# A change to a kernel

A Trainium2 kernel in raw Bass. Each change is traced through the code before it is run; then its result is given, and at the end why.

## The inputs

From the reference program:

~~~python
D_MODEL = 1024
BATCH = 1
SEQ = 512
DEPTH = 1
CHUNK = 64
Q_BLOCK = 128
NORM_EPS = 1e-6
MLA_HEADS = 8
MLA_Q_RANK = 384
MLA_KV_RANK = 256
MLA_NOPE = 64
MLA_ROPE = 32
MLA_QK_DIM = MLA_NOPE + MLA_ROPE
MLA_V = 64
ROPE_THETA = 10000.0
FOX_HEADS = 8
FOX_HEAD_DIM = 64
FOX_WIDTH = FOX_HEADS * FOX_HEAD_DIM
SSM_HEADS = 16
SSM_HEAD_DIM = 64
SSM_INNER = SSM_HEADS * SSM_HEAD_DIM
SSM_GROUPS = 2
SSM_STATE = 128
SSM_CONV = 4
SSM_XBC = SSM_INNER + 2 * SSM_GROUPS * SSM_STATE
D_FF = 2816
FFN_CONV = 3
N_BRANCH = 3
MLA_OUT = MLA_HEADS * MLA_V
MLA_IN = MLA_Q_RANK + MLA_KV_RANK + MLA_ROPE
FOX_IN = 3 * FOX_WIDTH + FOX_HEADS
SSM_IN = SSM_INNER + SSM_XBC + SSM_HEADS
GATE_IN = N_BRANCH * D_MODEL
D_IN = MLA_IN + FOX_IN + SSM_IN + GATE_IN
PLE_DIM = 256
BRANCH_WIDTH = D_MODEL // 2
N_BRANCH_2 = 4
SG_BLOCK = 128
SG_GROUPS = 4
SG_WIDTH = BRANCH_WIDTH
GLA_HEADS = 4
GLA_DK = 64
GLA_DV = BRANCH_WIDTH // GLA_HEADS
GLA_RANK = 16
GLA_TAU = 16.0
ATT_HEADS = 8
ATT_BAND = 9
def setup_inputs(seed=0):
    out = dict(first_inputs(seed))
    for name, value in second_inputs(seed + 1).items():
        if name != "x":
            out[name + "_2"] = value
    return out
def setup_inputs(seed=0):
    import zlib
    import numpy as np
    out = dict(_drawn_inputs(seed))
    spreads = {}
    factors = {'norm_mix_g': 3.041,
     'b_gate': 8.0,
     'mla_q_norm_g': 8.0,
     'mla_kv_norm_g': 8.0,
     'mla_q_gain': 8.0,
     'mla_k_gain': 8.0,
     'fox_q_gain': 8.0,
     'fox_k_gain': 8.0,
     'ssm_conv_b': 22.78,
     'ssm_D': 180.979,
     'ssm_norm_g': 20.242,
     'norm_ffn_g': 3.566,
     'ffn_conv_b': 7.219,
     'sg_ln_g_2': 42.073,
     'sg_ln_b_2': 172.765,
     'gla_b_a_2': 5.881,
     'gla_norm_g_2': 37.459,
     'conv_dw_b_2': 19.132,
     'conv_ln_g_2': 145.233,
     'conv_ln_b_2': 200.0,
     'b_gate_2': 29.6,
     'norm3_g_2': 200.0,
     'b_ple_gate_2': 200.0,
     'norm1_g_2': 2.783,
     'sg_b_2': 29.363,
     'gla_w_a2_2': 3.502,
     'att_rel_bias_2': 24.466,
     'norm2_g_2': 8.0,
     'p_2': 8.0,
     'w_ple_gate_2': 8.0,
     'w_ple_2': 8.0}
    for name, (base, spread) in spreads.items():
        noise = np.random.default_rng([zlib.crc32(name.encode()), seed]).standard_normal(out[name].shape)
        drawn = base * np.exp(spread * noise) if base else spread * noise
        out[name] = __import__('jax').numpy.asarray(drawn.astype(out[name].dtype))
    for name, factor in factors.items():
        out[name] = (out[name] * factor).astype(out[name].dtype)
    return out
~~~

## The kernel

This version passes the check below. Parts that the changes do not touch are left out, as marked.

~~~python
from contextlib import ExitStack
import numpy as np
import concourse.bass as bass
from concourse import mybir
F32 = mybir.dt.float32
F32R = mybir.dt.float32r
I32 = mybir.dt.int32
ALU = mybir.AluOpType
ACT = mybir.ActivationFunctionType
AX = mybir.AxisListType.X
P = 128
EPS = 1e-6
NEG = -1e30
STOP = None
KEEP = {"scores": 16, "weights": 4, "mix": 8, "state": 8, "chunk": 8}
STAGES = ["init", "norm1", "mla", "fox", "ssm", "gates1", "wout1", "ffn1a", "down1a", "ffn1b", "down1b",
          "convin", "band", "sgu", "gla", "gates2", "wout2", "ff2a", "down2a", "ff2b", "down2b", "ple"]
def build(nc, A, out):
    S, DM = A["x"].shape[1:]
    NT = S // P
    KT = DM // P
# ... lines 22 to 24 left out
    HEADS = 8
    HD = 64
    SH = A["ssm_D"].shape[1]
# ... lines 28 to 32 left out
    RING = 3
# ... lines 34 to 39 left out
    with ExitStack() as ctx:
# ... lines 41 to 59 left out
        W = sb("W", [P, RING, SLAB])
# ... lines 61 to 67 left out
        mask = sb("mask", [P, S])
# ... lines 69 to 80 left out
        posf = sb("posf", [P, NT])
        hb = sb("hb", [P, 8])
        drow = sb("drow", [P, SH])
# ... lines 84 to 89 stand in the diff
            n = int(np.prod(shape))
            v = (arena if area is None else area)[:, off:off + n]
            if len(shape) == 1:
                return v
            names = "abcd"[:len(shape)]
            return v.rearrange(f"p ({' '.join(names)}) -> p {' '.join(names)}",
                               **{c: s for c, s in zip(names, shape)})
        def bc(ap, shape):
            return ap.to_broadcast(shape)
# ... lines 99 to 129 left out
        mask_ready = sem("mask_ready")
# ... lines 131 to 159 left out
        rel_in = sem("rel_in")
        rel_tab = sem("rel_tab")
        rel_out = sem("rel_out")
        rel_tiles = sem("rel_tiles")
# ... lines 164 to 174 left out
        conv_scaled = sem("conv_scaled")
        conv_root_ready = sem("conv_root_ready")
        xw_ready = sem("xw_ready")
# ... lines 178 to 184 stand in the diff
            start = place[-1][1] + place[-1][2] if place else 0
            if start // P != (start + n - 1) // P:
                start = (start // P + 1) * P
# ... lines 188 to 199 left out
        param("norm1", krows("norm1_g_2"), KT)
# ... lines 201 to 223 left out
        stage_slabs = []
        XN, JUNK = 16384, 20480
# ... lines 226 to 231 stand in the diff
        def use(eng, name):
            eng.wait_ge(pe_done, R[name] + 1)
            return ps[R[name] % NB]
        def freed(ins, name):
            ins.then_inc(bank_free[R[name] % NB], 1)
# ... lines 237 to 240 left out
        SSQ = {0: 0, "ssm": 4, 1: 8, 2: 12, 3: 16, 4: 20, "final": 24}
        block = ctx.enter_context(nc.Block())
        @block.tensor
        def _(pe):
# ... lines 245 to 267 left out
            def gemm_f(name, w, kt, c0, tiles, src, n0=0):
                for c in range(tiles):
                    b = bank((name, n0 + c))
                    for k in range(kt):
                        sl = slice(c0 + c * P, c0 + (c + 1) * P)
                        mm = product(b[:, :], [x[:, k, sl] for x in w], src(k), k == 0, k == kt - 1)
                    mm.then_inc(pe_done, 1)
            def gemm_t(name, w, kt, c0, n, src, half=0):
                for t in range(NT):
                    b = bank((name, t, half))
                    for k in range(kt):
                        mm = product(b[:, 0:n], src(k, t), [x[:, k, c0:c0 + n] for x in w], k == 0, k == kt - 1)
                    mm.then_inc(pe_done, 1)
            def gemm_t_long(name, full, c0, src, half=0, k0=0, kn=None):
# ... lines 282 to 284 left out
                for ks in starts:
# ... lines 286 to 289 left out
                    for t in range(NT):
                        for k in range(kt):
                            mm = product(banks[t][:, :], src(ks + k, t), [x[:, k, :] for x in w],
# ... lines 293 to 327 left out
            def attention(tag, nth, before, lhs, rhs, v, p, pts, o, beside_scores=None):
# ... lines 329 to 362 left out
                for k in range(4):
                    b = bank((tag, "OT", k))
# ... lines 365 to 367 left out
            def turn_heads(tag, which, src, d):
                for h in range(HEADS):
                    b = bank((tag, which, h))
                    for t in range(NT):
                        tr = pe.transpose(b[0:d, t * P:(t + 1) * P], src[:, t, h, 0:d], ident[:, :])
# ... lines 373 to 377 left out
            def pe_mla():
# ... lines 379 to 419 left out
                turn_heads("mla", "QT", at(7168, NT, HEADS, DQ), DQ)
                pe.wait_ge(heads_ready, 2)
                turn_heads("mla", "KT", at(10240, NT, HEADS, DQ), DQ)
# ... lines 423 to 436 left out
                attention("mla", 0, ("mla", "KT", HEADS - 1), lambda h, t: QT[0:DQ, h, t * P:(t + 1) * P],
                          lambda h, n: KT_[0:DQ, h, 0:n],
                          at(13312, NT, 512), at(2048, 4, S), at(4096, 3, S), at(23552, NT, 512), beside_scores)
            def pe_fox():
                pe.wait_ge(heads_ready, 3)
                turn_heads("fox", "QT", beside(0, NT, HEADS, 66), 66)
# ... lines 443 to 448 left out
            def pe_ssm():
# ... lines 450 to 454 left out
                def turn_conv(c):
                    pe.wait_ge(act_ready, c + 1)
                    b = bank(("xtok", c))
                    src = acc[:, c % 2, :] if c < 8 else at(16384, 4, S)[:, c - 8, :]
# ... lines 459 to 476 left out
                SS = at(19456, S)
# ... lines 478 to 551 left out
            def pe_gates(tag, names):
                ys = pair(8192, 8)
                for n, (gate, br, kt) in enumerate(names):
                    for cc in range(2):
# ... lines 556 to 563 left out
                        def src(k, k0=k0):
# ... lines 565 to 584 left out
            def pe_wout(tag, name, need):
# ... lines 586 to 588 left out
                def src(k, t):
# ... lines 590 to 595 left out
            def pe_down(tag, name, k0, kn, need):
# ... lines 597 to 599 left out
                def src(k, t):
# ... lines 601 to 604 left out
                for half in range(2):
                    gemm_t_long(tag, full, 512 * half, src, half, k0, kn)
# ... lines 607 to 612 left out
            def pe_band():
                for i, name in enumerate(("aq", "ak")):
# ... lines 615 to 624 left out
                attention("band", 2, ("av", NT - 1, 0), lambda h, t: QT[part(h), h // 2, t * P:(t + 1) * P],
# ... lines 626 to 715 left out
            def column_sums(name, src):
                b = bank(name)
                for k in range(4):
                    mm = pe.matmul(b[:, :], ones[:, :], src[:, k, :], start=(k == 0), stop=(k == 3))
# ... lines 720 to 746 left out
            program = {
                "init": pe_init, "norm1": lambda: norm("n1", 0), "mla": pe_mla, "fox": pe_fox,
                "ssm": pe_ssm, "gates1": pe_gates1,
                "wout1": lambda: (pe_wout("wo1", "w_out", 8), norm("n2", 1)), "ffn1a": lambda: pe_ffn1(0, FA),
                "down1a": lambda: pe_down("dn1a", "ffn_w_down", 0, FA, FA), "ffn1b": lambda: pe_ffn1(FA, FT),
                "down1b": lambda: (pe_down("dn1b", "ffn_w_down", FA, FT - FA, FT), norm("n3", 2)),
                "convin": pe_convin, "band": pe_band, "sgu": pe_sgu, "gla": pe_gla, "gates2": pe_gates2,
# ... lines 754 to 757 left out
            for s in stages:
                program[s]()
# ... lines 760 to 762 left out
        def _(sp):
# ... lines 764 to 777 left out
            for i, (kt, cols, pieces) in enumerate(slabs):
# ... lines 779 to 782 left out
                dst = W[:, i % RING, 0:kt * cols].rearrange("p (k n) -> p k n", k=kt)
                c = 0
                for ap in pieces:
                    n = cols // len(pieces)
                    sp.dma_start(dst[:, :, c:c + n], ap).then_inc(slab_in[i % RING], 16)
                    c += n
            if STOP is None:
                dst = out[0].rearrange("(t p) d -> p t d", p=P)
                for t in range(NT):
                    sp.wait_ge(x_ready, NT + t + 1)
                    sp.dma_start(dst[:, t, :], X[:, t, :]).then_inc(out_done, 16)
# ... lines 794 to 800 left out
        def _(pool):
            chain = [0]
            def link(ins):
                chain[0] += 1
                ins.then_inc(pool_chain, 1)
                pool.wait_ge(pool_chain, chain[0])
            def chunk_mask():
                link(pool.memset(mask[:, :], 0.0))
                pool.memset(mask[0:64, S - 64:S], -NEG).then_inc(mask_ready, 1)
            def pool_fox():
                link(pool.memset(mask[:, :], 0.0))
                pool.affine_select(out=mask[:, S - P:S], in_=mask[:, S - P:S], compare_op=ALU.is_ge, fill=-NEG,
# ... lines 813 to 818 stand in the diff
                link(pool.memset(ones[:, :], 1.0))
                link(pool.affine_select(out=tri[:, :], in_=ones[:, :], compare_op=ALU.is_ge, fill=0.0,
                                        base=0, pattern=[[1, P]], channel_multiplier=-1))
                chunk_mask()
# ... lines 823 to 826 left out
            def pool_ssm():
# ... lines 828 to 837 left out
                for t in range(NT):
                    x = xt[:, t, :]
                    if t < NT - 1:
                        if t > 0:
                            use(pool, ("up", t - 1, 1))
                        pool.tensor_tensor(hv(xw), hv(x), bc(TS[:, t, 64:64 + SH].unsqueeze(2), HQ), ALU.mult)\
# ... lines 844 to 847 left out
                    pool.tensor_tensor(hv(x), hv(x), bc(drow[:, :].unsqueeze(2), HQ), ALU.mult).then_inc(xd_ready, 1)
            def pool_ffn1():
                pool.memset(at(12288, 4, 516)[:, :, 0:2], 0.0).then_inc(pool_zero, 1)
# ... lines 851 to 857 stand in the diff
                pool.wait_ge(glu_ready, 1)
                pool.tensor_scalar(y, glu[:, 0:S], pcol("dw_w", 3), pcol("dw_b", 3), ALU.mult, ALU.add)\
                    .then_inc(pool_taps, 1)
# ... lines 861 to 867 left out
                pool_add(y, tmp, TAPS - 1)
            def pool_add(y, tmp, j):
                pool.wait_ge(pool_prods, j)
# ... lines 871 to 886 stand in the diff
                if s == "band":
                    pool.drain().then_inc(gpsimd_end, 2)
                    pool_conv()
# ... lines 890 to 895 left out
        def _(act):
# ... lines 897 to 899 left out
            def split(upto):
                while made[0] < min(upto + 1, len(slabs)):
# ... lines 902 to 904 left out
                    act.activation(WH[:, j % RING, 0:n], W[:, j % RING, 0:n], ACT.Copy).then_inc(slab_hi, 1)
# ... lines 906 to 909 left out
            def link(ins):
                chain[0] += 1
                ins.then_inc(act_chain, 1)
                act.wait_ge(act_chain, chain[0])
# ... lines 914 to 929 left out
            def act_norm(n, gain, tag=None):
# ... lines 931 to 944 left out
                for k in range(KT):
                    b = use(act, (f"n{n + 1}", k))
                    act.activation(HH[:, k, :], b[:, :], ACT.Copy, scale=pcol(gain, k)).then_inc(hi_ready, 1)
            def attention(tag, nth, p, pts, dst, beside_scores=None):
                N = HEADS * NT
                base = N * nth
                for s in range(N + LAG_T):
                    if s < N:
                        n = (s % NT + 1) * P
                        taken(act, (tag, "S", s))
                        act.activation(p[:, s % 4, 0:n], p[:, s % 4, 0:n], ACT.Exp, bias=rowneg[:, s:s + 1],
                                       scale=-1.0, accum_out=rowsum[:, s:s + 1]).then_inc(probs_ready, 1)
# ... lines 957 to 959 left out
                    if 0 <= i < N:
                        n = (i % NT + 1) * P
                        b = use(act, (tag, "PT", i))
                        if i >= 3:
                            use(act, (tag, "O", i - 3))
# ... lines 965 to 971 stand in the diff
                    freed(act.activation(dst[0:d, h, :], b[0:d, :], ACT.Copy, scale=gq[0:d, gcol:gcol + 1]), (tag, which, h))
            def act_mla():
                cg, sq = split_at(2048, 5, S), at(15360, 5, S)
                for i in range(5):
                    b = result(("c", i))
                    act.activation(sq[:, i, :], b[:, :], ACT.Square).then_inc(squares_in, 1)
                    act.activation(cg[:, i, :], b[:, :], ACT.Copy,
                                   scale=pcol("q_g", i) if i < 3 else pcol("kv_g", i - 3)).then_inc(hi_ready, 1)
                b = result(("c", 5))
                freed(act.activation(at(1024, S)[0:ROPE, :], b[0:ROPE, :], ACT.Copy), ("c", 5))
# ... lines 982 to 995 left out
                for half in range(2):
                    for t in range(NT):
# ... lines 998 to 1000 left out
                        act.activation(K[:, t, hs, 0:NOPE], bv[:, :, 0:NOPE], ACT.Copy, scale=stat[:, 4 + t:5 + t])
                        freed(act.activation(V[:, t, hs, :], bv[:, :, NOPE:P], ACT.Copy, scale=stat[:, 4 + t:5 + t]), ("ukv", t, half))
# ... lines 1003 to 1009 left out
                for t in range(NT):
                    b = result(("fq", t, 0))
                    freed(act.activation(Qa[:, t, :, 0:HD], b[:, :].rearrange("p (h d) -> p h d", h=HEADS), ACT.Copy), ("fq", t, 0))
# ... lines 1013 to 1017 left out
                act_turn("mla", "QT", at(15360, HEADS, S), DQ, 0)
                act_turn("mla", "KT", at(19456, HEADS, S), DQ, 1)
# ... lines 1020 to 1023 left out
                def beside_scores(s):
                    if s == FK_AT:
                        split(slab_of["fk", 0, 0])
                        for t in range(NT):
                            b = result(("fk", t, 0))
                            freed(act.activation(Ka[:, t, :, 0:HD], b[:, :].rearrange("p (h d) -> p h d", h=HEADS), ACT.Copy), ("fk", t, 0))
# ... lines 1030 to 1040 left out
                    elif s == FV_AT:
                        split(slab_of["fv", 0, 0])
                        for t in range(NT):
                            b = result(("fv", t, 0))
                            freed(act.activation(V2[:, t, :], b[:, :], ACT.Copy), ("fv", t, 0))
                attention("mla", 0, at(2048, 4, S), at(4096, 3, S), at(0, 4, S), beside_scores)
            def softplus(v, a, ps_in, bias, scale, name):
                freed(act.activation(v, ps_in, ACT.Identity, bias=bias, scale=scale), name)
                taken(act, name)
                link(act.activation(a, v, ACT.Abs))
                link(act.activation(a, a, ACT.Exp, scale=-1.0))
                act.activation(a, a, ACT.Ln, bias=1.0).then_inc(soft_ready, 1)
            def act_fox():
                act_turn("fox", "QT", at(15360, HEADS, S), 66, 2)
                act_turn("fox", "KT", at(19456, HEADS, S), 66, 3)
                attention("fox", 1, at(4096, 4, S), at(11328, 3, S), at(2048, 4, S))
            def act_ssm():
# ... lines 1058 to 1064 left out
                def silu(c):
                    act.wait_ge(acc_ready, c + 1)
                    dst = acc[:, c % 2, :] if c < 8 else BC[:, c - 8, :]
                    act.activation(dst, acc[:, c % 2, :], ACT.Silu).then_inc(act_ready, 1)
                for c in range(12):
# ... lines 1070 to 1072 left out
                    freed(act.activation(raw[:, c % 2, 3:3 + S], b[:, :], ACT.Copy), ("xbc", c))
# ... lines 1074 to 1081 left out
                SS = at(19456, S)
# ... lines 1083 to 1085 left out
                for t in range(NT):
                    tok = slice(t * P, (t + 1) * P)
                    act.activation(w[:, tok], SS[0:SH, tok], ACT.Exp, scale=-1.0,
                                   bias=SS[0:SH, (t + 1) * P - 1:(t + 1) * P])
# ... lines 1090 to 1100 left out
                def scale(t):
                    act.wait_ge(ssm_rs, t + 1)
                    act.activation(xt[:, t, :], xt[:, t, :], ACT.Copy, scale=stat[:, t:t + 1]).then_inc(yn_ready, 1)
                for t in range(NT):
# ... lines 1105 to 1108 left out
                    if t > 0:
                        scale(t - 1)
# ... lines 1111 to 1113 left out
                scale(NT - 1)
            def act_gates(tag, kts, bname, sums):
# ... lines 1116 to 1118 left out
                for n, kt in enumerate(kts):
# ... lines 1120 to 1123 left out
                    for k in range(kt):
                        act.activation(ys[:, k0 + k, :], at(y0 + k * S, S), ACT.Copy).then_inc(hi_ready, 1)
                    y0 += kt * S
                    for cc in range(2):
                        for c in range(4):
# ... lines 1129 to 1132 left out
                            freed(act.activation(G[:, (i // 4) % 2, c, :], b[:, :], ACT.Sigmoid,
                                                 bias=pcol(bname, n * KT + cc * 4 + c)), ((tag, "g", n, cc), c))
                            i += 1
                        if n == len(kts) - 1:
                            for c in range(4):
# ... lines 1138 to 1140 left out
                                act.activation(mg[:, k, :], MG[:, k, :], ACT.Copy).then_inc(hi_ready, 1)
# ... lines 1142 to 1144 left out
            def act_ffn1(i0, i1):
# ... lines 1146 to 1151 left out
                def high(i):
                    act.wait_ge(prod_ready, i + 1)
                    act.activation(hh[:, i - i0, :], p[:, i % 2, :], ACT.Copy).then_inc(hi_ready, 1)
                for i in range(i0, i1 + 2):
                    if i < i1:
                        for c in range(2):
# ... lines 1158 to 1160 left out
                            freed(act.activation(raw[:, i % 2, c, 2:2 + S], b[:, :], ACT.Copy), (("up", i), c))
# ... lines 1162 to 1164 left out
                        high(i - 2)
            def act_band():
                QT, KT_, V = at(8192, 4, S), at(10240, 4, S), at(12288, NT, 512)
# ... lines 1168 to 1174 stand in the diff
                attention("band", 2, at(18432, 4, S), at(0, 3, S), at(4096, 4, S))
            def act_gla():
                act.dma_start(at(25344, 256)[0:16, :], A["gla_w_a2_2"][0]).then_inc(load_in, 16)
                b = result(("gasm", 0))
                freed(act.activation(at(22528, S)[0:16, :], b[0:16, :], ACT.Copy), ("gasm", 0))
                qz, kd = at(8192, 4, S), at(10240, 2, S)
                act.wait_ge(pool_zero, 6)
                for c in range(2):
                    b = result(("gqk", c))
                    for j in range(2):
                        rs = slice(64 * j, 64 * j + 64)
                        ins = act.activation(qz[rs, 2 * c + j, :], b[rs, :], ACT.Copy, scale=64 ** -0.5)
# ... lines 1187 to 1189 left out
                for c in range(2):
                    b = result(("gqk", 2 + c))
                    freed(act.activation(kd[:, c, :], b[:, :], ACT.Copy), ("gqk", 2 + c))
                lv, la = at(20480, 2, S), at(21504, 2, S)
                act.wait_ge(gate_bias_ready, 1)
                for c in range(2):
                    b = use(act, ("la", c))
                    freed(act.activation(lv[:, c, :], b[:, :], ACT.Identity, bias=stat2[:, c:c + 1], scale=-1.0), ("la", c))
                    taken(act, ("la", c))
                    link(act.activation(la[:, c, :], lv[:, c, :], ACT.Abs))
                    link(act.activation(la[:, c, :], la[:, c, :], ACT.Exp, scale=-1.0))
                    act.activation(la[:, c, :], la[:, c, :], ACT.Ln, bias=1.0).then_inc(soft_ready, 1)
# ... lines 1202 to 1205 left out
                for t in range(NT):
                    b = result(("gv", t, 0))
                    freed(act.activation(v[:, t, :], b[:, :], ACT.Copy), ("gv", t, 0))
                cum, ke = at(22528, 2, S), at(23552, 2, S)
                act.wait_ge(decay_sums_ready, 1)
                for c in range(2):
                    for j in range(8):
                        act.activation(ke[:, c, j * 64:(j + 1) * 64], cum[:, c, j * 64:(j + 1) * 64], ACT.Exp,
                                       scale=-1.0, bias=cum[:, c, j * 64 + 63:j * 64 + 64])
# ... lines 1215 to 1220 left out
                for t in range(NT):
                    b = use(act, ("go", t))
                    act.activation(at(10240, NT, 512)[:, t, :], b[:, :], ACT.Square)
                    freed(act.activation(at(22528, NT, 512)[:, t, :], b[:, :], ACT.Copy), ("go", t))
                    root(stat[:, 4 * t:4 * t + 4])
                dst = at(2048, 4, S)
                for k in range(4):
                    b = use(act, ("goT", k))
                    freed(act.activation(dst[:, k, :], b[:, :], ACT.Copy, scale=pcol("gla_g", k)), ("goT", k))
# ... lines 1230 to 1254 left out
            def act_conv_out():
                y = at(CONV, 4, S)
                for c in range(4):
                    act.wait_ge(conv_scaled, c + 1)
                    act.activation(y[:, c, :], y[:, c, :], ACT.Silu, scale=pcol("cl_g", c),
                                   bias=pcol("cl_b", c)).then_inc(conf_out, 1)
# ... lines 1261 to 1273 left out
            def act_ple():
# ... lines 1275 to 1280 left out
                for i in range(8):
                    if i == 4:
                        for k in range(2):
                            b = use(act, ("pT", k))
                            act.activation(pt[:, k, :], b[:, :], ACT.Copy).then_inc(hi_ready, 1)
# ... lines 1286 to 1291 left out
            program = {
                "init": act_init, "norm1": lambda: act_norm(0, "mix_g"), "mla": act_mla, "fox": act_fox,
                "ssm": act_ssm, "gates1": lambda: act_gates("G1", (4, 4, 8), "b_gate", 0),
                "wout1": lambda: act_norm(1, "ffn_g", "wo1"),
                "ffn1a": lambda: act_ffn1(0, FA),
                "down1a": lambda: act_only_splits("dn1a"), "ffn1b": lambda: act_ffn1(FA, FT),
                "down1b": lambda: act_norm(2, "norm1", "dn1b"), "convin": act_convin, "band": act_band, "sgu": act_sgu,
                "gla": act_gla, "gates2": lambda: act_gates("G2", (4, 4, 4, 4), "b_gate2", KT),
# ... lines 1300 to 1304 left out
            for k, s in enumerate(stages):
                if s in program:
                    program[s]()
                if s != "init":
# ... lines 1309 to 1311 left out
        def _(dve):
# ... lines 1313 to 1333 left out
            def low_of_product(dst, name, scale, hi):
                split(slab_of[name] + 1)
                high()
                freed(dve.scalar_tensor_tensor(dst, ps[R[name] % NB][:, :], scale, plain(hi), ALU.mult,
                                               ALU.subtract), name)
            def link(ins):
                chain[0] += 1
                ins.then_inc(dve_chain, 1)
                dve.wait_ge(dve_chain, chain[0])
# ... lines 1343 to 1351 left out
            def dve_tables():
# ... lines 1353 to 1360 left out
                link(dve.tensor_tensor(angle[:, 0], bc(posf[:, :].unsqueeze(2), [P, NT, H2]),
                                       bc(invf[:, :].unsqueeze(1), [P, NT, H2]), ALU.mult))
# ... lines 1363 to 1380 left out
                for j, (name, sc) in enumerate((("mla_qg", -DQ ** -0.5), ("mla_kg", 1.0),
                                                ("fox_qg", -HD ** -0.5), ("fox_kg", 1.0))):
                    link(dve.tensor_scalar(gq[:, j:j + 1], pcol(name, 0), sc, None, ALU.mult))
# ... lines 1384 to 1390 left out
            def scaled(t, nth, dst):
                dve.wait_ge(ssq_ready, SSQ[nth] + t + 1)
                rstd(stat[:, t:t + 1], DM)
                return dve.tensor_scalar(dst, X[:, t, :], stat[:, t:t + 1], None, ALU.mult)
            def dve_norm(n, gain, tag=None):
                if n == 1:
                    dve.wait_ge(x_again, 16)
                for half in range(2 if tag is not None else 0):
                    for t in range(NT):
                        add(tag, t, half)
# ... lines 1401 to 1406 stand in the diff
                    split(1)
                for k in range(KT):
                    low_of_product(HL[:, k, :], (f"n{n + 1}", k), pcol(gain, k), HH[:, k, :])
            def attention(tag, nth, p, mask, o, beside_scores=None):
                N = HEADS * NT
                base = N * nth
                for s in range(N + LAG_O + 1):
                    if s < N:
# ... lines 1415 to 1419 left out
                        freed(dve.tensor_tensor_reduce(out=p[:, s % 4, 0:n], in0=b[:, 0:n], in1=mask(s // NT)[:, S - n:S],
                                                 scale=1.0, scalar=3.0e38, op0=ALU.add, op1=ALU.min,
# ... lines 1422 to 1432 left out
            def head_norm(T, sq, d, col0, nth):
# ... lines 1434 to 1439 left out
                link(dve.tensor_tensor(Tv, Tv, bc(st.unsqueeze(2), [P, 32, d]), ALU.mult))
            def rope(T, gain, tmp):
                H2 = ROPE // 2
                Tv = T.rearrange("p t h d -> p (t h) d")
                link(dve.tensor_tensor(Tv[:, :, NOPE:DQ], Tv[:, :, NOPE:DQ],
                                       bc(gain[:, :].unsqueeze(1), [P, 32, ROPE]), ALU.mult))
                x1, x2 = T[:, :, :, NOPE:NOPE + H2], T[:, :, :, NOPE + H2:DQ]
                c = bc(cosin[:, 0].unsqueeze(2), [P, NT, HEADS, H2])
                s = bc(cosin[:, 1].unsqueeze(2), [P, NT, HEADS, H2])
                m = [tmp[:, i * 512:(i + 1) * 512].rearrange("p (t h d) -> p t h d", t=NT, h=HEADS) for i in range(4)]
                dve.tensor_tensor(m[0], x1, c, ALU.mult)
                dve.tensor_tensor(m[1], x2, s, ALU.mult)
                dve.tensor_tensor(m[2], x1, s, ALU.mult)
# ... lines 1453 to 1458 stand in the diff
                for i in range(5):
                    low_of_product(cl[:, i, :], ("c", i), pcol("q_g", i) if i < 3 else pcol("kv_g", i - 3),
                                   ch[:, i, :])
# ... lines 1462 to 1469 left out
                freed(dve.tensor_copy(K[:, :, :, NOPE:DQ],
                                     bc(b[:, 0:NT * ROPE].rearrange("p (t d) -> p t d", t=NT).unsqueeze(2),
                                        [P, NT, HEADS, ROPE])), "kr")
                split(slab_of["kr"] + 2)
                b = use(dve, "cstat")
                link(dve.tensor_scalar(stat[:, 0:4], b[:, 0:4], 1.0 / QR, None, ALU.mult))
                freed(dve.tensor_scalar(stat[:, 4:8], b[:, 4:8], 1.0 / KVR, None, ALU.mult), "cstat")
                taken(dve, "cstat")
                rstd(stat[:, 0:8], 1)
                dve.nop().then_inc(rst_ready, 1)
                dve_tables()
                Qf = at(7168, NT, HEADS * DQ)
                for half in range(2):
                    for t in range(NT):
                        b = result(("uq", t, half))
                        freed(dve.tensor_scalar(Qf[:, t, half * 384:half * 384 + 384], b[:, 0:384],
# ... lines 1486 to 1500 left out
                def beside_scores(s):
                    if s == 2:
# ... lines 1503 to 1505 left out
                        dve.tensor_tensor_scan(a, bc(ones[0:HEADS, 0:1], [HEADS, S]), v, 0.0, ALU.mult, ALU.subtract)\
# ... lines 1507 to 1526 left out
                dve.wait_ge(mask_ready, 1)
                attention("mla", 0, at(2048, 4, S), lambda h: mask, at(23552, NT, 512), beside_scores)
# ... lines 1529 to 1536 left out
            def fox_scale(T, col0):
# ... lines 1538 to 1541 left out
                dve.tensor_tensor(Tv, Tv, bc(st.unsqueeze(2), [P, 32, HD]), ALU.mult).then_inc(heads_ready, 1)
            def dve_fox():
                dve.wait_ge(mask_ready, 2)
                attention("fox", 1, at(4096, 4, S), lambda h: mask, at(23552, NT, 512))
            def dve_ssm():
                raw, acc = at(20480, 2, 516), at(21512, 2, S)
                xt, Bt = at(12288, NT, DM), at(18432, NT, 256)
                def take(c):
                    b = use(dve, ("xtok", c))
                    src = b[:, :].rearrange("p (t f) -> p t f", t=NT)
                    dst = xt[:, :, c * P:(c + 1) * P] if c < 8 else Bt[:, :, (c - 8) * P:(c - 7) * P]
                    freed(dve.tensor_copy(dst, src), ("xtok", c))
# ... lines 1554 to 1569 left out
                SS = at(19456, S)
# ... lines 1571 to 1579 left out
                for t in range(NT):
                    tok = slice(t * P, (t + 1) * P)
                    ins = dve.tensor_tensor_scan(SS[0:SH, tok], bc(ones[0:SH, 0:1], [SH, P]), a[:, tok], 0.0,
# ... lines 1583 to 1590 left out
                last = dve.tensor_copy(EB[0:SH, :, :],
                                       bc(SS[96:96 + SH, :].rearrange("p (t l) -> p t l", t=NT)[:, :, P - 1:P],
# ... lines 1593 to 1611 left out
                def variance(t):
                    roots[0] += 1
                    dve.wait_ge(ssq_ready, SSQ["ssm"] + t + 1)
# ... lines 1615 to 1619 left out
                def keep(t):
                    for half in range(2):
                        b = use(dve, ("yT", t, half))
                        freed(dve.tensor_tensor(YT[:, 4 * half:4 * half + 4, t * P:(t + 1) * P],
                                                b[:, :].rearrange("p (k i) -> p k i", k=4),
                                                bc(pcol("ssm_g", 4 * half, 4).unsqueeze(2), [P, 4, P]), ALU.mult),
                              ("yT", t, half))
                for t in range(NT):
# ... lines 1628 to 1630 left out
                    dve.tensor_tensor(hv(xdt), hv(x), bc(TS[:, t, 32:32 + SH].unsqueeze(2), HQ), ALU.mult)\
                        .then_inc(xdt_ready, 1)
                    b = use(dve, ("cb", t))
                    freed(dve.tensor_tensor(cbm, b[:, 0:2 * P].rearrange("p (g i) -> p g i", g=2),
                                           bc(tri[:, :].unsqueeze(1), [P, 2, P]), ALU.mult), ("cb", t))
# ... lines 1636 to 1645 left out
                    def mix(q):
# ... lines 1647 to 1651 left out
                        dve.tensor_tensor(M[:, q % 2], tmp[:, i % 2, :].rearrange("p (h i) -> p h i", h=4),
                                          bc(cbm[:, q // 2:q // 2 + 1, :], [P, 4, P]), ALU.mult)\
# ... lines 1654 to 1660 left out
                    if t > 0:
                        for g in range(2):
                            hs = slice(8 * g, 8 * g + 8)
                            b = use(dve, ("yo", t, g))
                            freed(dve.tensor_tensor(hv(xsc[:, :]), hv(b[:, :]),
                                                   bc(TS[:, t, 96 + 8 * g:104 + 8 * g].unsqueeze(2), [P, 8, HD]),
# ... lines 1667 to 1670 left out
                    if t < NT - 1:
                        for g in range(2):
                            sl = slice(g * 512, (g + 1) * 512)
                            b = use(dve, ("up", t, g))
                            if t > 0:
                                taken(dve, ("up", t - 1, g))
                                link(dve.tensor_tensor(hv(St[:, sl]), hv(St[:, sl]),
                                                       bc(CD[:, t * SH + 8 * g:t * SH + 8 * g + 8].unsqueeze(2),
# ... lines 1679 to 1700 left out
            def dve_gates(tag, kts):
# ... lines 1702 to 1709 left out
                for n, kt in enumerate(kts):
# ... lines 1711 to 1716 left out
                    for cc in range(2):
                        for c in range(4):
# ... lines 1719 to 1722 left out
                            dst = MG[:, k, :] if n == 0 else tmp[:, i % 2, :]
                            freed(dve.tensor_tensor(dst, b[:, :], g, ALU.mult), ((tag, "b", n, cc), c))
# ... lines 1725 to 1744 left out
            def dve_ffn1(i0, i1):
                raw, acc, p = at(12288, 2, 2, 516), at(14352, 2, 2, S), at(16400, 2, S)
                hh, hl = split_at(0, i1 - i0, S), split_at((i1 - i0) * S, i1 - i0, S)
                for i in range(i0, i1 + 2):
# ... lines 1749 to 1766 left out
                    if i - 2 >= i0:
                        high()
# ... lines 1769 to 1780 stand in the diff
                for h in range(HEADS):
                    ins = dve.scalar_tensor_tensor(bias[:, h, :], bias[:, h, :], -1.0, mask[:, :],
                                                   ALU.mult, ALU.add)
                link(ins)
                attention("band", 2, at(18432, 4, S), lambda h: bias[:, h, :], at(20992, NT, 512))
            def dve_gla():
# ... lines 1787 to 1794 left out
                for c in range(2):
                    for j in range(8):
                        sl = slice(64 * j, 64 * j + 64)
                        ins = dve.tensor_tensor_scan(cum[:, c, sl], bc(ones[:, 0:1], [P, 64]), la[:, c, sl], 0.0,
# ... lines 1799 to 1834 left out
                for t in range(NT):
# ... lines 1836 to 1840 left out
                    link(dve.tensor_tensor(ov, ov, bc(st.unsqueeze(2), [P, 4, P]), ALU.mult))
# ... lines 1842 to 1844 left out
            def dve_sgu():
# ... lines 1846 to 1849 left out
                j = beside_products(slab_of["su", 0] - 2, slab_of["su", 0] - 1, 4,
                                    TAPS_BAND * (slab_of["av", NT - 1, 0] + 1 - slab_of["aq", 0]))
# ... lines 1852 to 1862 left out
                link(dve.tensor_tensor(v, v, bc(g.unsqueeze(1), [P, NT, 512]), ALU.mult))
                dve.tensor_tensor(v, v, bc(bb.unsqueeze(1), [P, NT, 512]), ALU.add).then_inc(sgu_values_ready, 1)
# ... lines 1865 to 1872 left out
                dst, tmp = at(0, 4, S), at(14848, S)
                copied(("su", 3))
                for k in range(4):
                    b = use(dve, ("mx", k))
                    freed(dve.tensor_tensor(tmp.rearrange("p (t i) -> p t i", t=NT),
                                           b[:, :].rearrange("p (t i) -> p t i", t=NT),
                                           bc(sb_[:, k:k + 1, :], [P, NT, P]), ALU.add), ("mx", k))
                    taken(dve, ("mx", k))
                    dve.tensor_tensor(dst[:, k, :], tmp, u[:, k, :], ALU.mult).then_inc(sgu_out, 1)
# ... lines 1882 to 1939 left out
            def dve_ple():
                bias, g, gs, tmp = at(2048, DM), at(4096, 2, 512), at(12288, 2, NT, 512), at(5120, 512)
                th, tl = split_at(0, 2, S), split_at(2 * S, 2, S)
                dve.wait_ge(load_in, 16 * 8)
                for i in range(8):
# ... lines 1945 to 1951 left out
                    freed(dve.tensor_tensor(g[:, i % 2, :], b[:, :], bias[:, half * 512:half * 512 + 512],
# ... lines 1953 to 1965 left out
            program = {
                "init": dve_init, "norm1": lambda: dve_norm(0, "mix_g"), "mla": dve_mla, "fox": dve_fox,
                "ssm": dve_ssm, "gates1": lambda: dve_gates("G1", (4, 4, 8)), "wout1": lambda: dve_norm(1, "ffn_g", "wo1"),
                "ffn1a": lambda: dve_ffn1(0, FA),
                "down1a": lambda: dve_add("dn1a"), "ffn1b": lambda: dve_ffn1(FA, FT),
                "down1b": lambda: dve_norm(2, "norm1", "dn1b"), "convin": dve_convin, "band": dve_band, "sgu": dve_sgu,
                "gla": dve_gla, "gates2": lambda: dve_gates("G2", (4, 4, 4, 4)), "wout2": lambda: dve_norm(3, "norm2", "wo2"),
# ... lines 1973 to 1976 left out
            for k, s in enumerate(stages):
                if s in program:
                    program[s]()
                if s != "init":
# ... lines 1981 to 2000 left out
~~~

## The check

Each version is built for the chip and then run in the instruction-level simulator with its race detector on. The run must end, and the outputs must be finite and agree with the reference within bounds. A version can fail by a data race, a semaphore race, a deadlock, NaN or inf, wrong values, a read of memory that it has not written, or a refusal by the build. The simulator fills memory that was never written with NaN and refuses most reads of bytes that still belong to an earlier tile.

## Change 1, to the kernel above

~~~diff
--- before.py
+++ after.py
@@ -84,6 +84,10 @@
         ps = [ctx.enter_context(nc.psum_tensor(f"ps{i}", [P, 512], F32)) for i in range(NB)]
         def split_at(off, *shape):
             return at(off, *shape, area=arena_r)
+        def backwards(ap):
+            return in_tiles(ap)[:, :, ::-1]
+        def in_tiles(ap):
+            return ap.rearrange("p (t i) -> p t i", t=NT)
         def plain(ap):
             return ap.bitcast(F32)
         def at(off, *shape, area=None):
@@ -178,7 +182,7 @@
         xd_ready = sem("xd_ready")
         ssm_rs = sem("ssm_rs")
         ple_gates_ready = sem("ple_gates_ready")
-        rel_dram = nc.dram_tensor("rel_dram", [HEADS, P, 640], F32, kind="Internal").ap()
+        rel_dram = nc.dram_tensor("rel_dram", [HEADS, 640], F32, kind="Internal").ap()
         col = {}
         place = []
         def param(name, ap, n):
@@ -226,6 +230,7 @@
         TAPS = A["conv_dw_w_2"].shape[1]
         CONV_TMP = 2048
         TAPS_BAND = 3
+        BIAS = 14336
         GLU, CONV = 23040, 6144
         first_params = [p for p in place if p[1] < P]
         slab_of = {}
@@ -813,6 +818,7 @@
                                    base=0, pattern=[[-1, P]], channel_multiplier=1).then_inc(mask_ready, 1)
             def pool_init():
                 pool.memset(rows[:, :, :], 0.0).then_inc(rows_zero, 1)
+                pool.dma_start(at(0, 320)[0:HEADS, :], A["att_rel_bias_2"][0]).then_inc(rel_in, 16)
                 link(pool.memset(ident[:, :], 0.0))
                 link(pool.affine_select(out=ident[:, :], in_=ident[:, :], compare_op=ALU.not_equal, fill=1.0,
                                         base=0, pattern=[[-1, P]], channel_multiplier=1))
@@ -851,7 +857,15 @@
             def pool_gla():
                 pool.memset(at(16384, NT, 2, 256), 0.0).then_inc(pool_zero, 1)
                 pool.memset(at(8192, 4, S), 0.0).then_inc(pool_zero, 1)
+            def pool_norm1():
+                pool.wait_ge(rel_tab, 1)
+                pool.dma_start(rel_dram, at(512, 640)[0:HEADS, :]).then_inc(rel_out, 16)
+                pool.wait_ge(rel_out, 16)
             def pool_convin():
+                bias = at(BIAS, HEADS, 512)
+                for h in range(HEADS):
+                    src = bass.AP(rel_dram.tensor, h * 640, [[1, P], [1, 512]])
+                    pool.dma_start(bias[:, h, :], src).then_inc(rel_tiles, 16)
                 pool.memset(at(GLU, 4, 542)[:, :, 0:30], 0.0).then_inc(pool_zero, 1)
             def pool_conv():
                 glu, y, tmp = at(GLU, 4, 542)[:, 3, :], at(CONV, 4, S)[:, 3, :], at(CONV_TMP, 2, S)
@@ -871,16 +885,9 @@
                 pool.wait_ge(pool_taps, j)
                 pool.tensor_tensor(y, y, tmp[:, j % 2, :], ALU.add).then_inc(pool_taps, 1)
             def pool_band():
-                chunk_mask()
-                pool.dma_start(at(18432, 320)[0:HEADS, :], A["att_rel_bias_2"][0]).then_inc(rel_in, 16)
-                pool.wait_ge(rel_tab, 1)
-                pool.dma_start(rel_dram, bc(at(18752, 640)[0:HEADS, :].unsqueeze(1), [HEADS, P, 640])).then_inc(rel_out, 16)
-                pool.wait_ge(rel_out, 16)
-                bias = at(14336, HEADS, 512)
-                for h in range(HEADS):
-                    src = bass.AP(rel_dram.tensor, h * P * 640 + P - 1, [[639, P], [1, 512]])
-                    pool.dma_start(bias[:, h, :], src).then_inc(rel_tiles, 16)
-            program = {"init": pool_init, "fox": pool_fox, "band": pool_band, "ssm": pool_ssm, "ffn1a": pool_ffn1, "gla": pool_gla, "convin": pool_convin}
+                link(pool.memset(mask[:, :], 0.0))
+                pool.memset(mask[64:P, S - 64:S], -NEG).then_inc(mask_ready, 1)
+            program = {"init": pool_init, "norm1": pool_norm1, "fox": pool_fox, "band": pool_band, "ssm": pool_ssm, "ffn1a": pool_ffn1, "gla": pool_gla, "convin": pool_convin}
             for k, s in enumerate(stages):
                 if s in program:
                     program[s]()
@@ -965,7 +972,8 @@
                         freed(act.activation(pts[:, i % 3, 0:n], b[:, 0:n], ACT.Copy), (tag, "PT", i))
                 for k in range(4):
                     b = use(act, (tag, "OT", k))
-                    freed(act.activation(dst[:, k, :], b[:, :], ACT.Copy), (tag, "OT", k))
+                    src = backwards(b[:, :]) if tag == "band" else in_tiles(b[:, :])
+                    freed(act.activation(in_tiles(dst[:, k, :]), src, ACT.Copy), (tag, "OT", k))
             def act_turn(tag, which, dst, d, gcol):
                 for h in range(HEADS):
                     b = use(act, (tag, which, h))
@@ -1168,7 +1176,8 @@
                 for name, dst, sc in (("aq", QT, -HD ** -0.5), ("ak", KT_, 1.0)):
                     for c in range(4):
                         b = result((name, c))
-                        freed(act.activation(dst[:, c, :], b[:, :], ACT.Copy, scale=sc), (name, c))
+                        src = backwards(b[:, :]) if name == "aq" else in_tiles(b[:, :])
+                        freed(act.activation(in_tiles(dst[:, c, :]), src, ACT.Copy, scale=sc), (name, c))
                 for t in range(NT):
                     b = result(("av", t, 0))
                     freed(act.activation(V[:, t, :], b[:, :], ACT.Copy), ("av", t, 0))
@@ -1401,6 +1410,7 @@
                         if half == 1:
                             scaled(t, n, at(XN, NT, DM)[:, t, :]).then_inc(xn_ready, 1)
                 if tag is None:
+                    dve_rel_table()
                     taken(dve, ("par", 0))
                     for t in range(NT):
                         scaled(t, n, at(XN, NT, DM)[:, t, :]).then_inc(xn_ready, 1)
@@ -1453,6 +1463,13 @@
                 link(dve.tensor_tensor(m[3], x2, c, ALU.mult))
                 link(dve.tensor_tensor(x1, m[0], m[1], ALU.subtract))
                 link(dve.tensor_tensor(x2, m[2], m[3], ALU.add))
+            def dve_rel_table():
+                rb, ext = at(0, 320), at(512, 640)
+                dve.wait_ge(rel_in, 16)
+                r8, e8 = rb[0:HEADS, :], ext[0:HEADS, :]
+                dve.tensor_copy(e8[:, 0:255], bc(r8[:, 319:320], [HEADS, 255]))
+                dve.tensor_copy(e8[:, 255:575], r8[:, ::-1])
+                dve.tensor_copy(e8[:, 575:640], bc(r8[:, 0:1], [HEADS, 65])).then_inc(rel_tab, 1)
             def dve_mla():
                 Q, K = at(7168, NT, HEADS, DQ), at(10240, NT, HEADS, DQ)
                 ch, cl = split_at(2048, 5, S), split_at(2048 + 5 * S, 5, S)
@@ -1769,12 +1786,7 @@
                         dve.tensor_tensor(hl[:, i - 2 - i0, :], p[:, i % 2, :], plain(hh[:, i - 2 - i0, :]),
                                           ALU.subtract).then_inc(h_ready, 1)
             def dve_band():
-                rb, ext, bias = at(18432, 320), at(18752, 640), at(14336, HEADS, 512)
-                dve.wait_ge(rel_in, 16)
-                r8, e8 = rb[0:HEADS, :], ext[0:HEADS, :]
-                dve.tensor_copy(e8[:, 0:255], bc(r8[:, 319:320], [HEADS, 255]))
-                dve.tensor_copy(e8[:, 255:575], r8[:, ::-1])
-                dve.tensor_copy(e8[:, 575:640], bc(r8[:, 0:1], [HEADS, 65])).then_inc(rel_tab, 1)
+                bias = at(BIAS, HEADS, 512)
                 beside_products(slab_of["aq", 0], slab_of["av", NT - 1, 0], TAPS_BAND, 0)
                 dve.wait_ge(rel_tiles, 16 * HEADS)
                 dve.wait_ge(mask_ready, 3)
~~~

### Trace

1. Hunks in order.
 - New helpers `backwards` and `in_tiles`.
 - `rel_dram` shrinks to [8, 640].
 - `BIAS = 14336` is new.
 - `pool_init` loads the table to arena 0..319.
 - `pool_norm1` is new: it waits `rel_tab`, stores 512..1151 to DRAM and waits `rel_out`.
 - `pool_convin` gains eight tile loads into 14336..18431.
 - `pool_band` loses its DMAs and masks partitions 64..127.
 - ACT's `OT` copy and its `aq` copy read PSUM tile by tile, reversed for band.
 - `dve_norm` calls `dve_rel_table` when `tag is None`.
 - `dve_band` loses the table code.

2. Tile loads, as index arithmetic. The old source offset was h·P·640 + 127 + 639p + j, which is row p, element 127 − p + j. The new one, `h * 640, [[1, P], [1, 512]]`, gives element p + j. If partition p now holds query 127 − p of its tile, the old formula for that query gives 127 − (127 − p) + j = p + j, so they agree. The largest index is 127 + 511 = 638, below 640. For h = 7 the last element is 7·640 + 638 = 5118, below 5120. No read leaves the tensor. Rows overlap only in the source, and the Trainium skill's DMA page allows a source to repeat elements.

3. Does the query order really reverse? `backwards(b[:, :])` views the bank as [128, 4, 128] and reverses the last dim. Column t·128 + i of QT therefore receives query t·128 + 127 − i. The destination `in_tiles(dst[:, c, :])` is also [128, 4, 128]. The `lhs` slice `t * P:(t + 1) * P` takes one whole tile, so score partition p is query 127 − p. Tiles are not permuted, so n = (t+1)·128 and the columns `S - n:S` stay right. Keys and V stay forward (`ak` uses `in_tiles`), and row maxima and sums are per partition, so they follow the rows.

4. Mask. The old rule hid the last 64 keys from queries 0..63. Those queries are now at partitions 127..64, and `mask[64:P, S - 64:S]` names exactly them. The whole mask is zeroed first under `link`, so the two Pool writes are ordered by a semaphore. `mask_ready` counts init 1, fox 2, band 3, and `dve_band` waits 3. The init mask for mla still comes from the untouched `chunk_mask`.

5. Is the output restored? `OT` holds queries along its columns, in reversed order per tile. The band copy reads the bank with `backwards` and writes forward, so column t·128 + i of dst gets bank column t·128 + 127 − i, which is query i. mla and fox take `in_tiles` on both sides, an identity. Both reversed reads are PSUM reads by ScalarE, 4-byte elements at aligned addresses. Partitions come from dim 0 with its normal step; only the last free dim goes backwards. The Trainium skill's PSUM page allows ScalarE reads of any dtype there, and states no rule against a negative element step; `r8[:, ::-1]` shows the builder forming one in an AP.

6. Table producers. `dve_rel_table` waits `rel_in` 16, raised by the sole DMA in `pool_init`. Its copies fill 0..254, 255..574 and 575..639, all 640 columns on 8 partitions. Only the third increments `rel_tab`; do the first two land earlier? VectorE is a strict FIFO by the skill, and the VectorE page says an op starts after the previous one's pipeline drains, so the third completion covers the others. The three outputs are disjoint and none reads another. It is called for n = 0 only: the stages wout1, down1b, wout2 and down2b pass a tag, so `rel_tab` reaches 1 on its first use.

7. Deadlock question. DVE in norm1 waits a DMA that Pool issued in init after only `rows` was memset. Pool in norm1 waits `rel_tab`, which DVE gives before `taken(dve, ("par", 0))`. Nothing printed makes DVE's table wait on Pool's norm1. The cycle does not exist.

8. DRAM order. Pool waits `rel_out` 16 in norm1, and the same Pool queue issues the eight reads later, in convin. Sixteen means all data landed, whatever the shape. Each tile load adds 16 to `rel_tiles`, 128 in all, and DVE waits 16·8 = 128, the full total, so no partial count can satisfy it.

9. Arena 0..319 and 512..1151 in init and norm1. Printed norm1 buffers are XN 16384..20479 and JUNK from 20480, with HH and HL addressed by name. HH feeds products while mla writes 2048 onward. mla's `at(1024, S)[0:ROPE, :]` on ACT overlaps the DMA source at 1024..1151, partitions 0..7. Could ACT write there while the DMA reads? Pool leaves norm1 only after `rel_out`, which means the read is over. The link to ACT is the end-of-stage code at `if s != "init":`, whose lines are left out. `pool.drain().then_inc(gpsimd_end, 2)` at band shows Pool takes part in a stage count. The explicit wait before norm1's end then closes it. The init lines that might use low arena words are also left out.

10. Arena 14336..18431 in convin. The loads now begin one stage earlier than in the old code. XN's 16384..18431 was used in down1b, and that stage end separates them. GLU at 23040, CONV at 6144..8191 and CONV_TMP at 2048..3071 miss the range. convin's other temporaries are left out. In band, V ends at 14336 and p begins at 18432, so bias fits exactly between them. DVE's in-place negate comes after the `rel_tiles` wait.

11. Removed waits. `dve_band` lost `rel_in`/`rel_tab` and `pool_band` lost `rel_tab`/`rel_out`; each has its counterpart in norm1. `rb` and `ext` at 18432 and 18752 are no longer read anywhere printed.

12. Weighing: the arithmetic of reversal, bias and mask agrees, and every new wait has its full producer. The riskiest accesses are the table store against mla's write at 1024, closed by `pool.wait_ge(rel_out, 16)` with the stage end, and the early tile loads beside unprinted convin buffers. The forecast is a pass, with a data race there as the remaining doubt.

Verdict before the run: it passes the check (chance of passing: 82 in 100).

### Result

The version passed the check. It also gave the right result on a Trainium2 chip.

## Why change 1 passed

A near version was refused by the build:

~~~text
ValueError: I-11535: neuron-cc cannot compile the DMA traced at kernel.py:864. Its source access pattern on rel_dram is [[-1, 128], [1, 512]] ([step, count] in elements, after Bass reshaped it to match the other side), starting at element 127. Dim 0 has a step of -1, and only a later dim may step backwards through DRAM. Issue one DMA for each step of dim 0, or copy in forward order and reorder afterwards (a matmul with a flipped identity reverses the partitions of finite values).
  line 2004, in kernel: r = _run(nc, [arrays], core_ids=[0])
~~~

From that version to this one (the hunks that bear on the fault; 4 others are left out):

~~~diff
--- before.py
+++ after.py
@@ -85,4 +85,8 @@
         def split_at(off, *shape):
             return at(off, *shape, area=arena_r)
+        def backwards(ap):
+            return in_tiles(ap)[:, :, ::-1]
+        def in_tiles(ap):
+            return ap.rearrange("p (t i) -> p t i", t=NT)
         def plain(ap):
             return ap.bitcast(F32)
@@ -853,13 +858,12 @@
                 pool.memset(at(16384, NT, 2, 256), 0.0).then_inc(pool_zero, 1)
                 pool.memset(at(8192, 4, S), 0.0).then_inc(pool_zero, 1)
-            def pool_mla():
-                pool.dma_start(at(22528, 320)[0:HEADS, :], A["att_rel_bias_2"][0]).then_inc(rel_in, 16)
+            def pool_norm1():
                 pool.wait_ge(rel_tab, 1)
-                pool.dma_start(rel_dram, at(22848, 640)[0:HEADS, :]).then_inc(rel_out, 16)
+                pool.dma_start(rel_dram, at(512, 640)[0:HEADS, :]).then_inc(rel_out, 16)
                 pool.wait_ge(rel_out, 16)
             def pool_convin():
                 bias = at(BIAS, HEADS, 512)
                 for h in range(HEADS):
-                    src = bass.AP(rel_dram.tensor, h * 640 + P - 1, [[-1, P], [1, 512]])
+                    src = bass.AP(rel_dram.tensor, h * 640, [[1, P], [1, 512]])
                     pool.dma_start(bias[:, h, :], src).then_inc(rel_tiles, 16)
                 pool.memset(at(GLU, 4, 542)[:, :, 0:30], 0.0).then_inc(pool_zero, 1)
@@ -882,6 +886,7 @@
                 pool.tensor_tensor(y, y, tmp[:, j % 2, :], ALU.add).then_inc(pool_taps, 1)
             def pool_band():
-                chunk_mask()
-            program = {"init": pool_init, "mla": pool_mla, "fox": pool_fox, "band": pool_band, "ssm": pool_ssm, "ffn1a": pool_ffn1, "gla": pool_gla, "convin": pool_convin}
+                link(pool.memset(mask[:, :], 0.0))
+                pool.memset(mask[64:P, S - 64:S], -NEG).then_inc(mask_ready, 1)
+            program = {"init": pool_init, "norm1": pool_norm1, "fox": pool_fox, "band": pool_band, "ssm": pool_ssm, "ffn1a": pool_ffn1, "gla": pool_gla, "convin": pool_convin}
             for k, s in enumerate(stages):
                 if s in program:
@@ -968,5 +973,6 @@
                 for k in range(4):
                     b = use(act, (tag, "OT", k))
-                    freed(act.activation(dst[:, k, :], b[:, :], ACT.Copy), (tag, "OT", k))
+                    src = backwards(b[:, :]) if tag == "band" else in_tiles(b[:, :])
+                    freed(act.activation(in_tiles(dst[:, k, :]), src, ACT.Copy), (tag, "OT", k))
             def act_turn(tag, which, dst, d, gcol):
                 for h in range(HEADS):
@@ -1171,5 +1177,6 @@
                     for c in range(4):
                         b = result((name, c))
-                        freed(act.activation(dst[:, c, :], b[:, :], ACT.Copy, scale=sc), (name, c))
+                        src = backwards(b[:, :]) if name == "aq" else in_tiles(b[:, :])
+                        freed(act.activation(in_tiles(dst[:, c, :]), src, ACT.Copy, scale=sc), (name, c))
                 for t in range(NT):
                     b = result(("av", t, 0))
~~~

The place most likely to break was the Toeplitz read of the shrunken table. One row of 640 per head replaces 128 copies, so each partition must start one element away from its neighbour.

The near version kept forward query order and read `h * 640 + P - 1, [[-1, P], [1, 512]]`. The build refused it: by the message, dim 0 of a DRAM access may not step by -1; only a later dim may step backwards.

The line that holds here is `src = bass.AP(rel_dram.tensor, h * 640, [[1, P], [1, 512]])`. Dim 0 steps +1 and the last element for head 7 is 5118 of 5120. Partition p therefore carries the bias of query 127 − p, so the queries must be reversed to match. `backwards(b[:, :])` does that for `aq` through a free-dim reversal on ScalarE, `mask[64:P, S - 64:S]` moves the masked half, and the band `OT` copy reverses back.

The rule on dim 0 comes from the message; the agreement of the four reversals comes from the code.

The trace in hindsight. The forecast was right. Steps 2 to 5 decided it: bias, query, mask and output reversals agree.

Step 6 gives a false reason for "the third completion covers the others": the VectorE page says that a next op that is not held starts earlier than the drain, and calls the DRAIN "not a data-visibility fence". The run found no race there, so the conclusion itself is not shown false. What stands is three disjoint writes with the increment on the third, as the old `dve_band` also had.

Step 2 never tested the step sign of dim 0, the point on which the near version was refused.

Steps 9 and 10 rested on left-out lines (stage ends, init and convin buffers). The passing run settles those races for the simulator, and the correct chip result settles that the reversed PSUM read runs there.

To carry over. When a DMA's DRAM access pattern is rebuilt to skew rows, check that dim 0 does not step backwards; if the order is flipped to avoid that, check that operand, bias, mask and output all flip together.
